# A change to a kernel

A Trainium2 kernel in raw Bass. Each change is traced through the code before it is run; then its result is given, and at the end why.

## The inputs

From the reference program:

~~~python
D_MODEL = 1024
BATCH = 1
SEQ = 256
DEPTH = 2
EPS = 1e-6
ROPE_THETA = 10000.0
NEG_INF = -1e30
D_FF = 2816
N_BRANCH = 3
MIX_WIDTH = 512
MLA_HEADS = 8
MLA_Q_RANK = 256
MLA_KV_RANK = 128
MLA_NOPE = 64
MLA_ROPE = 32
MLA_V = 64
MLA_QK = MLA_NOPE + MLA_ROPE
ATTN_BLOCK_Q = 128
GDN_HEADS = 4
GDN_DK = 128
GDN_DV = 128
GDN_CONV = 4
GDN_CHUNK = 64
MOBA_HEADS = 8
MOBA_DH = 64
MOBA_BLOCK = 256
MOBA_TOPK = 3
MOBA_QCHUNK = 64
IN_SPLITS = (
    MLA_Q_RANK,
    MLA_KV_RANK,
    MLA_ROPE,
    GDN_HEADS * GDN_DK,
    GDN_HEADS * GDN_DK,
    GDN_HEADS * GDN_DV,
    GDN_HEADS,
    GDN_HEADS,
    GDN_HEADS * GDN_DV,
    3 * MOBA_HEADS * MOBA_DH,
    N_BRANCH * D_MODEL,
)
D_IN = sum(IN_SPLITS)
SC_GROUPS = 8
SC_WIDTH = 512
SC_WIDTH_CONV = 3
CF_GROUPS = 8
CF_WIDTH = 512
CF_WIDTH_CONV = 31
EV_IN = 3 * SC_WIDTH + 2 * CF_WIDTH
EV_OUT_IN = SC_WIDTH + CF_WIDTH
LRU_HEADS = 8
LRU_WIDTH = 512
LRU_BLOCK = LRU_WIDTH // LRU_HEADS
LRU_CONV = 4
LRU_C = 8.0
def setup_inputs(seed=0):
    out = dict(first_inputs(seed))
    for name, value in second_inputs(seed + 1).items():
        if name != "x":
            out[name + "_2"] = value
    return out
def setup_inputs(seed=0):
    import zlib
    import numpy as np
    out = dict(_drawn_inputs(seed))
    spreads = {}
    factors = {'ffa_norm': 2.938,
     'mla_cq_norm': 8.0,
     'mla_ckv_norm': 8.0,
     'mla_q_norm': 8.0,
     'mla_k_norm': 8.0,
     'gdn_out_norm': 4.845,
     'moba_q_norm': 8.0,
     'moba_k_norm': 8.0,
     'ffb_norm': 3.761,
     'ev_cf_conv_b_2': 20.542,
     'ev_cf_ln_g_2': 21.388,
     'ev_cf_ln_b_2': 64.0,
     'od_lru_conv_b_2': 200.0,
     'od_lru_ba_2': 200.0,
     'od_lru_bx_2': 200.0,
     'od_q_norm_g_2': 143.672,
     'od_k_norm_g_2': 154.743,
     'ffn_conv_b_2': 64.0,
     'mix_norm_g_2': 2.86,
     'ffn_norm_g_2': 8.0,
     'od_lru_wa_2': 47.504,
     'od_lru_wx_2': 29.104,
     'od_lru_lam_2': 48.304,
     'od_lru_conv_w_2': 8.0}
    for name, (base, spread) in spreads.items():
        noise = np.random.default_rng([zlib.crc32(name.encode()), seed]).standard_normal(out[name].shape)
        drawn = base * np.exp(spread * noise) if base else spread * noise
        out[name] = jnp.asarray(drawn.astype(out[name].dtype))
    for name, factor in factors.items():
        out[name] = (out[name] * factor).astype(out[name].dtype)
    return out
~~~

## The kernel

This version passes the check below. Parts that the changes do not touch are left out, as marked.

~~~python
from contextlib import ExitStack
import numpy as np
import concourse.bass as bass
from concourse import mybir
F32 = mybir.dt.float32
F32R = mybir.dt.float32r
ACT = mybir.ActivationFunctionType
ALU = mybir.AluOpType
AX = mybir.AxisListType
PART = 128
TOK = 256
TT = TOK // PART
DM = 1024
KC = DM // PART
FF = 2816
FT = FF // PART
DEPTH = 2
EPS = 1e-6
NEG = -1e30
UC = 1024
# ... lines 21 to 26 stand in the diff
QR, KVR = 256, 128
GH, GD, GK = 4, 128, 4
CFK, SCK = 31, 3
POOL_TAPS = 9
PE_TAPS = 7
DVE_TAPS = CFK - POOL_TAPS - PE_TAPS
DG, DH, DD = 3, 4, 64
DW = DG * DH * DD
# ... lines 35 to 41 stand in the diff
    def run(name, count):
        nonlocal n
        at[name] = n
        n += count
    for l in range(DEPTH):
        run(("ffa", l), 3 * FT)
# ... lines 48 to 69 left out
def order():
# ... lines 71 to 76 left out
    def ffn(key):
# ... lines 78 to 103 left out
STREAM, POS = order()
# ... lines 105 to 111 left out
HALVED, N_HALVED = columns(
# ... lines 113 to 115 left out
WHOLE, N_WHOLE = columns(
# ... lines 117 to 121 left out
CONST, N_CONST = columns(
    [("ident", 128), ("tri", 128), ("m0", 128), ("m0t", 128), ("mt", (LEVELS - 1) * 128), ("causal", 128),
     ("cosm", TT * 32), ("sinm", TT * 32), ("cosl", TT * 16), ("sinl", TT * 16)])
LATE, N_LATE = columns([("dneg", 9 * 128), ("wa", 512), ("wx", 512)])
# ... lines 126 to 142 left out
    for step, band in ((1, j >= i), (4, (i - j) % 4 == 0), (16, (i - j) % 16 == 0)):
# ... lines 144 to 162 left out
        self.sem, self.steps, self.done = sem, {s: n for n, s in enumerate(steps)}, 0
# ... lines 164 to 187 left out
def build(nc, stream, params, consts, late_in, x_in, out):
    with ExitStack() as ctx:
        def sb(name, shape, dt=F32):
            return ctx.enter_context(nc.sbuf_tensor(name, shape, dt))
        def sem(name):
            return ctx.enter_context(nc.semaphore(name))
# ... lines 194 to 200 left out
        par = sb("par", [PART, N_HALVED + N_WHOLE])
        con = sb("con", [PART, N_CONST])
        ones = sb("ones", [PART, PART])
        nhalf = sb("nhalf", [PART, 64])
        sc = sb("sc", [PART, 512])
# ... lines 206 to 208 left out
        ps = ctx.enter_context(nc.psum_tensor("ps", [PART, 8, 512], F32))
        raw_loaded = [sem(f"raw_loaded{i}") for i in range(RAW)]
        params_loaded, gain_loaded, stored = sem("params_loaded"), sem("gain_loaded"), sem("stored")
# ... lines 212 to 217 stand in the diff
        lo_copied, gu_added = sem("lo_copied"), sem("gu_added")
        x_ready, sq_ready, stat_ready, var_ready = sem("x_ready"), sem("sq_ready"), sem("stat_ready"), sem("var_ready")
        rs_ready, diag_ready, bc_ready = sem("rs_ready"), sem("diag_ready"), sem("bc_ready")
        hn_ready, h_hi_ready, h_ready = sem("hn_ready"), sem("h_hi_ready"), sem("h_ready")
        gate_act, gu_ready, gu_hi_ready, gu_split = sem("gate_act"), sem("gu_ready"), sem("gu_hi_ready"), sem("gu_split")
        conv_in, conv_used = sem("conv_in"), sem("conv_used")
        dve_chain, act_chain, pool_chain = sem("dve_chain"), sem("act_chain"), sem("pool_chain")
        loop_chain = sem("loop_chain")
        cb_ready, conv_ready, silu_th = sem("cb_ready"), sem("conv_ready"), sem("silu_th")
        z_th, zs_ready, m_ready, gate_evac = sem("z_th"), sem("zs_ready"), sem("m_ready"), sem("gate_evac")
        scores_ready, nmax_ready, exp_done, p_ready = sem("scores_ready"), sem("nmax_ready"), sem("exp_done"), sem("p_ready")
        pt_ps, pt_ready, o_ready, o_hi, o_split = sem("pt_ps"), sem("pt_ready"), sem("o_ready"), sem("o_hi"), sem("o_split")
        merge_read, mix_ready, mix_hi, mix_split = sem("merge_read"), sem("mix_ready"), sem("mix_hi"), sem("mix_split")
        pe_ev = [Events(sem("pe_step"), PE_STEPS)]
        dve_ev = [Events(sem("dve_step"), DVE_STEPS)]
        act_ev = [Events(sem("act_step"), ACT_STEPS)]
        pool_ev = [Events(sem("pool_step"), POOL_STEPS)]
        PE, DV, AC, PO = pe_ev[0], dve_ev[0], act_ev[0], pool_ev[0]
# ... lines 236 to 239 left out
        cf_th, sc_copy, pair_read, b_read = sem("cf_th"), sem("sc_copy"), sem("pair_read"), sem("b_read")
        lru_copy, dil_copy = sem("lru_copy"), sem("dil_copy")
# ... lines 242 to 254 left out
        def half(name, i=0, n=1):
            lo, _ = HALVED[name]
            return par[:, lo + i:lo + i + n]
        def whole(name, i=0, n=1):
            lo, _ = WHOLE[name]
# ... lines 260 to 264 left out
        def bank(b, lo=0, hi=512):
            return ps[:, b, lo:hi]
        def flat(ap):
            return ap.rearrange("p a b -> p (a b)")
        def over(ap, n):
            return ap.unsqueeze(2).broadcast_to([PART, ap.shape[1], n])
        def each(ap, n):
            return ap.unsqueeze(1).broadcast_to([PART, n, ap.shape[1]])
        def reg(lo, *dims):
            n = int(np.prod(dims))
            v = arena[:, lo:lo + n]
            return v if len(dims) == 1 else v.rearrange("p (a b) -> p a b", b=dims[-1])
# ... lines 277 to 323 left out
        gflat = gates[:, :, :].rearrange("p a b -> p (a b)")
        late = gflat[:, 0:N_LATE]
# ... lines 326 to 331 stand in the diff
        csb = reg(3400, 4, TOK)
        ysc = reg(4500, 4, TOK)
        o2 = reg(5600, 8, TOK)
# ... lines 335 to 338 left out
        lx = reg(0, 4, TOK + LK - 1)
        lg = reg(1040, 4, TOK)
        xc = reg(2064, 4, TOK)
        qkv = reg(3088, TT, 3 * DW)
# ... lines 343 to 354 left out
        def _(sp):
            g0 = N_HALVED + WHOLE["ffa", 0][0]
            sp.dma_start(par[:, g0:g0 + KC], params[:, g0:g0 + KC]).then_inc(gain_loaded, 16)
            for i in range(2):
# ... lines 359 to 365 stand in the diff
            def load_ffn(n0):
# ... lines 367 to 374 stand in the diff
                        sp.wait_ge(split_ready, 3 * r + u - RAW + 1)
                        sp.dma_start(raw[:, u % RAW, :], stream[bass.ds(3 * r + u + shift, 1)].rearrange("o p n -> (o p) n")
# ... lines 377 to 384 left out
            for c in range(KC):
                sp.wait_ge(x_ready, 8 * (NORMS - 1) + c + 1)
                sp.dma_start(out[:, c, :], x[:, c, :]).then_inc(stored, 16)
            sp.wait_ge(stored, 16 * KC)
            sp.wait_ge(late_loaded, 16)
        @block.scalar
        def _(act):
            chain = [0]
            def link(ins):
                chain[0] += 1
                ins.then_inc(act_chain, 1)
                act.wait_ge(act_chain, chain[0])
            def split(u, j=0):
                if u >= UNITS:
                    return
                act.wait_ge(raw_loaded[u % RAW], 16 * (u // RAW + 1 + 2 * j))
                if u >= SLOTS:
                    act.wait_ge(unit_used, u - SLOTS + 1 + 6 * j)
                nc.scalar.activation(w_hi[:, u % SLOTS, :], raw[:, u % RAW, :], ACT.Copy).then_inc(hi_ready, 1)
            def norm(t):
                for c in range(KC):
                    act.wait_ge(x_ready, 8 * (t - 1) + c + 1)
                    nc.scalar.activation(tmp[:, c, :], x[:, c, :], ACT.Square).then_inc(sq_ready, 1)
                for c in range(KC):
                    act.wait_ge(hn_ready, 8 * before(t) + c + 1)
                    nc.scalar.activation(a_hi[:, c, :], tmp[:, c, :], ACT.Copy).then_inc(h_hi_ready, 1)
            def ffn_norm(t, gain):
                def high(c):
                    nc.scalar.activation(a_hi[:, c, :], x[:, c, :], ACT.Copy, scale=whole(gain, c)).then_inc(h_hi_ready, 1)
                def square(c):
                    nc.scalar.activation(tmp[:, c, :], x[:, c, :], ACT.Square).then_inc(sq_ready, 1)
                if t == 0:
                    act.dma_start(raw[:, 0, :], stream[0]).then_inc(raw_loaded[0], 16)
                    for i in range(2, KC // 2):
                        act.dma_start(x[:, 2 * i:2 * i + 2, :], x_in[:, 2 * i:2 * i + 2, :]).then_inc(x_loaded[i], 16)
                    act.wait_ge(consts_set, 1)
                    nc.scalar.activation(sc[:, 0:1], ones[:, 0:1], ACT.Copy)
# ... lines 422 to 433 stand in the diff
                    act.wait_ge(x_ready, 8 * (t - 1) + c + 1)
                    high(c)
                for c in range(KC):
                    square(c)
            def gating(F, p, j=0):
                act.wait_ge(gs_ready, F + 1 + 2 * j)
                nc.scalar.activation(th2[:, p, :], gus[:, p, 0:TOK], ACT.Tanh, scale=0.5).then_inc(gate_act, 1)
            def low_half(p, u_end, j=0):
                act.wait_ge(unit_used, u_end + 6 * j)
                nc.scalar.activation(glo, ps[:, 4 + 2 * p:6 + 2 * p, TOK:512], ACT.Copy).then_inc(lo_copied, 1)
            def gu_high(F, p, used, j=0):
                act.wait_ge(gu_ready, F + 1 + 2 * j)
                if used:
                    act.wait_ge(unit_used, used + 6 * j)
                nc.scalar.activation(a_hi[:, 8 + p, :], gu2[:, p, :], ACT.Copy).then_inc(gu_hi_ready, 1)
            def ffn(n0, F0, conv=False):
# ... lines 450 to 469 left out
                    return [n0 + 3 * f - 2 + i for i in range(3)]
                if n0 == POS["ffa", 1]:
# ... lines 472 to 477 stand in the diff
                    tile(3, three(3), j)
# ... lines 479 to 481 left out
            def gate_tile(l, i):
                act.wait_ge(unit_used, gate_at(l, i) + 1)
                nc.scalar.activation(gates[:, i, :], bank(6 + i % 2, 0, TOK), ACT.Tanh, scale=0.5).then_inc(gate_evac, 1)
            def exp_scores(g, scale, rs=None):
                p = g % 2
                by = (lambda e, tt: scale) if rs is None else (lambda e, tt: rs[:, 8 * tt + 2 * (g % 4) + e:8 * tt + 2 * (g % 4) + e + 1])
                neg, sums, _, _ = pair_stats(p)
                act.wait_ge(nmax_ready, g + 1)
                for e in range(2):
                    nc.scalar.activation(Pb[p][:, e, 0:128], bank(e, 0, 128), ACT.Exp, bias=neg[:, e:e + 1], scale=by(e, 0),
                                         accum_out=sums[:, e:e + 1])
                    i = nc.scalar.activation(Pb[p][:, e, 128:384], bank(e, 128, 384), ACT.Exp, bias=neg[:, 2 + e:3 + e],
                                             scale=by(e, 1), accum_out=sums[:, 2 + e:3 + e])
# ... lines 495 to 521 left out
            def mixer(l):
# ... lines 523 to 537 left out
                for p in range(6):
# ... lines 539 to 542 left out
                    for q in range(2):
                        c = 2 * p + q
                        i = nc.scalar.activation(y[:, c, :], bank((2 + p) % 6, q * TOK, (q + 1) * TOK), ACT.Copy,
                                                 scale=half(("gconv", l), GK * c + GK - 1))
# ... lines 547 to 549 left out
                    if p == 4:
# ... lines 551 to 555 left out
                        for f in range(3):
                            i = nc.scalar.activation(a_hi[:, 8 + f, :], bank(6 + f // 2, (f % 2) * TOK, (f % 2 + 1) * TOK), ACT.Copy,
                                                     scale=whole(("cgain", l), f))
# ... lines 559 to 668 left out
            def even():
# ... lines 670 to 672 left out
                def products(count):
                    for n in range(tap[0], min(tap[0] + count, 4 * POOL_TAPS)):
                        i, k = 2 * (n // (2 * POOL_TAPS)) + n % 2, CFK - POOL_TAPS + n % (2 * POOL_TAPS) // 2
                        act.wait_ge(pair_read, i + 1)
                        if n >= 8:
                            act.wait_ge(part_sum, n - 7)
                        nc.scalar.activation(tapped[:, n % 8, :], ub[:, i, k:k + TOK], ACT.Copy,
                                             scale=half("cfconv", CFK * i + k)).then_inc(tap_ready, 1)
                    tap[0] += count
                def diagonals(i):
                    for k in range(PE_TAPS):
                        e = nc.scalar.activation(wdiag[:, PE_TAPS * i + k, :], ident, ACT.Copy,
                                                 scale=half("cfconv", CFK * i + DVE_TAPS + k))
# ... lines 686 to 692 stand in the diff
                        diagonals(i)
                for i in range(4):
                    u = n0 + 8 + 2 * i
                    split(u + AHEAD); split(u + 1 + AHEAD)
                    act.wait_ge(unit_used, u + 2)
                    nc.scalar.activation(csb[:, i, :], bank((4, 5, 0, 1)[i], 0, TOK), ACT.Copy).then_inc(sc_copy, 1)
# ... lines 699 to 716 left out
                for p in range(2):
                    act.wait_ge(*DV2.at(0, f"yb{p}"))
                    nc.scalar.activation(flat(lnth[:, 2 * p:2 * p + 2, :]), flat(cf[:, 2 * p:2 * p + 2, :]), ACT.Tanh
                                         ).then_inc(*AC2.sig(0, f"lnth{p}"))
                split(e0 + 2 + AHEAD)
                for p in range(2):
                    act.wait_ge(*DV2.at(0, f"o2_{p}"))
                    nc.scalar.activation(a_hi[:, 12 + 2 * p:14 + 2 * p, :], o2[:, 4 + 2 * p:6 + 2 * p, :], ACT.Copy
# ... lines 725 to 727 left out
            def odd():
                n0 = POS["lru_in"]
# ... lines 730 to 738 stand in the diff
                act.wait_ge(lru_copy, 4)
                nc.scalar.activation(gin, lg, ACT.Square).then_inc(*AC2.sig(0, "lgsq"))
# ... lines 741 to 743 left out
                        split(d0 + i + AHEAD)
                def dil_evac(i):
# ... lines 746 to 752 stand in the diff
                dil_split(0, 1, 2, 3)
                dil_evac(0)
                act.wait_ge(*DV2.at(0, "gin"))
                nc.scalar.activation(gin, gin, ACT.Tanh, scale=0.7978845608028654).then_inc(*AC2.sig(0, "gth"))
# ... lines 757 to 762 left out
                for i in range(4):
                    q = nc.scalar.activation(thr[:, i, :], bank(6 + i // 2, (i % 2) * TOK, (i % 2 + 1) * TOK), ACT.Tanh,
                                             scale=0.5, bias=half("lru_ba", i))
# ... lines 766 to 768 left out
                for i in range(4):
                    q = nc.scalar.activation(thi[:, i, :], bank(4 + i // 2, (i % 2) * TOK, (i % 2 + 1) * TOK), ACT.Tanh,
                                             scale=0.5, bias=half("lru_bx", i))
# ... lines 772 to 789 left out
                def d_exps(h):
# ... lines 791 to 793 left out
                    for g in range(DG):
                        rs = [drs["q"][:, 12 * j + DH * g + h:12 * j + DH * g + h + 1] for j in range(TT)]
                        nc.scalar.activation(Pd[p][:, g, 0:128], bank(3 * p + g, 0, 128), ACT.Exp, bias=s[:, 0:1],
                                             scale=rs[0], accum_out=s[:, 2 + g:3 + g])
                        q = nc.scalar.activation(Pd[p][:, g, 128:384], bank(3 * p + g, 128, 384), ACT.Exp, bias=s[:, 1:2],
                                                 scale=rs[1], accum_out=s[:, 5 + g:6 + g])
# ... lines 800 to 822 left out
            def d_turned(h):
                act.wait_ge(d_ptps, h + 1)
                nc.scalar.activation(PTd[h % 2], ps[:, 3 * (h % 2):3 * (h % 2) + 3, 0:384], ACT.Copy).then_inc(d_pt, 1)
            def d_high(pair):
                act.wait_ge(d_o, pair + 1)
                nc.scalar.activation(a_hi[:, 12 + pair, :], bank(6 + pair, 0, TOK), ACT.Copy).then_inc(d_hi, 1)
            t, F = 0, 0
            for l in range(DEPTH):
                ffn_norm(t, ("ffa", l)); t += 1
                ffn(POS["ffa", l], F); F += FT
                act.wait_ge(params_loaded, 32)
                norm(t); t += 1
                mixer(l)
                ffn_norm(t, ("ffb", l)); t += 1
                ffn(POS["ffb", l], F); F += FT
# ... lines 838 to 844 stand in the diff
        @block.gpsimd
        def _(pool):
# ... lines 847 to 852 left out
            def norm(t):
                pool.wait_ge(var_ready, t + 1)
                rsqrt(sc[:, 4:6], sc[:, 2:4]).then_inc(rs_ready, 1)
# ... lines 856 to 905 left out
        def _(dve):
# ... lines 907 to 914 left out
            def link(ins):
                need(tick(ins))
            V.memset(ones[:], 1.0).then_inc(consts_set, 1)
            def split(u, j=0):
                if u >= UNITS:
                    return
                dve.wait_ge(hi_ready, u + 1 + 6 * j)
                V.tensor_tensor(w_lo[:, u % SLOTS, :], raw[:, u % RAW, :], w_hi[:, u % SLOTS, :], ALU.subtract
                                ).then_inc(split_ready, 1)
            def update(t, units, factor, gain=None):
                for c in range(KC):
                    if c < KC - 2:
                        dve.wait_ge(bank_done, 3 * (t - 1) + c // 2 + 1)
                    else:
                        dve.wait_ge(unit_used, units)
                    V.scalar_tensor_tensor(x[:, c, :], bank(c // 2, (c % 2) * TOK, (c % 2 + 1) * TOK), factor, x[:, c, :],
                                           ALU.mult, ALU.add).then_inc(x_ready, 1)
                if gain:
# ... lines 933 to 940 stand in the diff
            def variance(t, b=6):
                dve.wait_ge(stat_ready, t + 1)
                V.tensor_scalar(sc[:, 2:4], bank(b, 0, 2), 1.0 / DM, EPS, ALU.mult, ALU.add).then_inc(var_ready, 1)
            def scales(t):
                dve.wait_ge(rs_ready, t + 1)
                V.tensor_scalar(diag[:, 0:128], ident, sc[:, 4:5], None, ALU.mult)
                V.tensor_scalar(diag[:, 128:256], ident, sc[:, 5:6], None, ALU.mult).then_inc(diag_ready, 1)
                dve.wait_ge(bc_ready, t + 1)
            def gained_low(t, c, gain):
# ... lines 950 to 953 left out
                else:
                    dve.wait_ge(x_ready, 8 * (t - 1) + c + 1)
                V.scalar_tensor_tensor(a_lo[:, c, :], x[:, c, :], whole(gain, c), a_hi[:, c, :], ALU.mult, ALU.subtract
                                       ).then_inc(h_ready, 1)
            def norm(t, gain):
                variance(t)
                scales(t)
                def low(c):
                    dve.wait_ge(h_hi_ready, 8 * t + c + 1)
                    V.tensor_tensor(a_lo[:, c, :], tmp[:, c, :], a_hi[:, c, :], ALU.subtract).then_inc(h_ready, 1)
                for c in range(KC):
                    V.scalar_tensor_tensor(tmp[:, c, :], x[:, c, :], whole(gain, c), bank(7, 0, TOK), ALU.mult, ALU.mult
                                           ).then_inc(hn_ready, 1)
                    if c >= 2:
# ... lines 968 to 973 stand in the diff
                                each(rrow, 2), ALU.mult).then_inc(gs_ready, 1)
            def added(p, W, j=0):
                dve.wait_ge(lo_copied, W + 2 * j)
                V.tensor_tensor(gus[:, p, :].rearrange("p (a b) -> p a b", b=TOK), ps[:, 4 + 2 * p:6 + 2 * p, 0:TOK], glo, ALU.add
                                ).then_inc(gu_added, 1)
            def scaled(F, p, j=0):
                v = gus[:, p, :].rearrange("p (a b) -> p a b", b=TOK)
                dve.wait_ge(gu_added, wide_tiles(F) + 2 * j)
                V.tensor_tensor(v, v, each(rrow, 2), ALU.mult).then_inc(gs_ready, 1)
# ... lines 983 to 992 left out
            def ffn(n0, F0, t, conv=False):
# ... lines 994 to 1020 left out
                    return [n0 + 3 * f - 2 + i for i in range(3)]
                if n0 == POS["ffa", 1]:
# ... lines 1023 to 1031 stand in the diff
                with dve.Fori(0, (FT - 4) // 2) as j:
                    tile(2, three(2), j)
# ... lines 1034 to 1058 left out
            def score_max(g, scale, rs=None):
                neg, _, mx, _ = pair_stats(g % 2)
# ... lines 1061 to 1072 left out
            def normalise(g):
                p = g % 2
                _, sums, _, rec = pair_stats(p)
# ... lines 1076 to 1150 left out
            def mixer(l):
# ... lines 1152 to 1166 left out
                beta, sp, g = sc[:, 104:112], sc[:, 232:240], sc[:, 240:248]
# ... lines 1168 to 1315 left out
                step = [0]
# ... lines 1317 to 1415 left out
            def even():
# ... lines 1417 to 1419 left out
                link(V.memset(cx[:, :, 0:SCK - 1], 0.0))
                last = [0, 0]
                def taps(lo, hi):
                    for n in range(lo, min(hi, 4 * DVE_TAPS)):
                        pair, k, q = n // (2 * DVE_TAPS), n % (2 * DVE_TAPS) // 2, n % 2
                        i = 2 * pair + q
                        w = half("cfconv", CFK * i + k)
                        if k == 0:
                            dve.wait_ge(pair_read, i + 1)
                            last[q] = tick(V.tensor_scalar(cf[:, i, :], ub[:, i, 0:TOK], w, whole("cfbias", i), ALU.mult, ALU.add))
                        else:
# ... lines 1431 to 1444 stand in the diff
                        split(u + AHEAD)
                        u += 1
# ... lines 1447 to 1454 stand in the diff
                    for k in range(SCK):
                        for i in (2 * q, 2 * q + 1):
                            w = whole("scconv", SCK * i + k)
                            if k == 0:
                                dve.wait_ge(pair_read, 5 + i)
                                n[i] = tick(V.tensor_scalar(ysc[:, i, :], cx[:, i, 0:TOK], w, None, ALU.mult))
                            else:
                                need(n[i])
                                n[i] = tick(V.scalar_tensor_tensor(ysc[:, i, :], cx[:, i, k:k + TOK], w, ysc[:, i, :], ALU.mult, ALU.add))
# ... lines 1464 to 1471 stand in the diff
                                    ALU.subtract).then_inc(*DV2.sig(0, f"ysc_lo{q}"))
                split(b0 + AHEAD)
                taps(step, 4 * DVE_TAPS)
# ... lines 1475 to 1477 left out
                link(V.tensor_tensor(flat(cf), flat(cf), flat(cfp), ALU.add))
                dve.wait_ge(*PE2.at(0, "cfps"))
                for p in range(2):
                    v = flat(cf[:, 2 * p:2 * p + 2, :])
# ... lines 1482 to 1516 left out
                for p in range(2):
                    dve.wait_ge(*AC2.at(0, f"lnth{p}"))
                    V.scalar_tensor_tensor(flat(o2[:, 4 + 2 * p:6 + 2 * p, :]), flat(lnth[:, 2 * p:2 * p + 2, :]), 1.0,
                                           flat(cf[:, 2 * p:2 * p + 2, :]), ALU.add, ALU.mult).then_inc(*DV2.sig(0, f"o2_{p}"))
                for p in range(2):
                    dve.wait_ge(*AC2.at(0, f"o2_hi{p}"))
                    V.tensor_tensor(a_lo[:, 12 + 2 * p:14 + 2 * p, :], o2[:, 4 + 2 * p:6 + 2 * p, :], a_hi[:, 12 + 2 * p:14 + 2 * p, :],
# ... lines 1524 to 1526 left out
            def odd():
                n0 = POS["lru_in"]
# ... lines 1529 to 1539 stand in the diff
                            for i in (2 * q, 2 * q + 1):
                                w = whole("lruconv", LK * i + k)
                                if k == 0:
                                    n[i] = tick(V.tensor_scalar(xc[:, i, :], lx[:, i, 0:TOK], w, whole("lrubias", i), ALU.mult, ALU.add))
                                    continue
                                need(n[i])
                                e = V.scalar_tensor_tensor(xc[:, i, :], lx[:, i, k:k + TOK], w, xc[:, i, :], ALU.mult, ALU.add)
                                if (k, i) == (LK - 1, 3):
# ... lines 1548 to 1556 left out
                sp = sc[:, 296:300]
# ... lines 1558 to 1632 left out
                V.scalar_tensor_tensor(flat(thi), flat(gin), 0.5, flat(tqb), ALU.mult, ALU.mult).then_inc(*DV2.sig(0, "ylru"))
# ... lines 1634 to 1641 left out
                V.tensor_tensor(a_lo[:, 12 + pair, :], bank(6 + pair, 0, TOK), a_hi[:, 12 + pair, :], ALU.subtract).then_inc(d_lo, 1)
            split(0)
# ... lines 1644 to 1651 stand in the diff
            for l in range(DEPTH):
                t += 1
                ffn(POS["ffa", l], F, t - 1); F += FT
                if l == 0:
                    dve.wait_ge(params_loaded, 32)
                    V.tensor_scalar(par[:, 0:N_HALVED], par[:, 0:N_HALVED], 0.5, None, ALU.mult).then_inc(halved, 1)
                    dve.wait_ge(halved, 1)
                update(t, POS["ffa", l] + 3 * FT, 1.0)
                norm(t, ("mix", l)); t += 1
                mixer(l)
# ... lines 1662 to 1675 stand in the diff
                return nc.tensor.matmul(o, a, b, start=start, stop=stop, **k)
            def ffn_stat(t):
                if t == 0:
                    pe.wait_ge(consts_set, 1)
                    pe.wait_ge(consts_loaded, 16)
                for q in range(2):
                    pe.wait_ge(sq_sum, 2 * FFN_NORMS.index(t) + q + 1)
                    for j in range(TT):
                        i = mm(bank(5, j, j + 1), ssum[:, q, 128 * j:128 * j + 128], ones[:, 0:1], start=(q == 0 and j == 0),
                               stop=(q == 1), skip_group_check=True)
                i.then_inc(stat_ready, 1)
            def ffn_spread(t):
                pe.wait_ge(diag_ready, t + 1)
                mm(bank(5, 0, TOK), ones[:], diag[:]).then_inc(bc_ready, 1)
            def norm(t):
                for c in range(KC):
                    pe.wait_ge(sq_ready, 8 * t + c + 1)
                    for j in range(TT):
                        i = mm(bank(6, j, j + 1), tmp[:, c, 128 * j:128 * j + 128], ones[:, 0:1], start=(c == 0 and j == 0),
                               stop=(c == KC - 1), skip_group_check=True)
                i.then_inc(stat_ready, 1)
                pe.wait_ge(diag_ready, t + 1)
                mm(bank(7, 0, TOK), ones[:], diag[:]).then_inc(bc_ready, 1)
            def fm(u, o, j=0, t=None, middle=None):
                s = u % SLOTS
                pe.wait_ge(split_ready, u + 1 + 6 * j)
                for k in range(KC):
                    if t is not None:
                        pe.wait_ge(h_ready, 8 * t + k + 1)
                    if middle and k == KC // 2:
                        middle()
                    w = slice(k * 128, (k + 1) * 128)
                    mm(o, w_hi[:, s, w], a_hi[:, k, :], start=(k == 0), stop=False)
                    mm(o, w_hi[:, s, w], a_lo[:, k, :], start=False, stop=False)
                    i = mm(o, w_lo[:, s, w], a_hi[:, k, :], start=False, stop=(k == KC - 1))
                i.then_inc(unit_used, 1)
# ... lines 1712 to 1719 left out
            def fm_pair(u, b, t):
                s = [(u + q) % SLOTS for q in range(2)]
                o = [bank(b, q * TOK, (q + 1) * TOK) for q in range(2)]
                for k in range(KC):
                    w = slice(k * 128, (k + 1) * 128)
                    pe.wait_ge(h_hi_ready, 8 * t + k + 1)
                    for q in range(2):
                        if k == 0:
                            pe.wait_ge(split_ready, u + q + 1)
                        mm(o[q], w_hi[:, s[q], w], a_hi[:, k, :], start=(k == 0 and q == 0), stop=False, skip_group_check=True)
                        mm(o[q], w_lo[:, s[q], w], a_hi[:, k, :], start=False, stop=False, skip_group_check=True)
                for k in range(KC):
                    w = slice(k * 128, (k + 1) * 128)
                    pe.wait_ge(h_ready, 8 * t + k + 1)
                    for q in range(2):
                        i = mm(o[q], w_hi[:, s[q], w], a_lo[:, k, :], start=False, stop=(k == KC - 1), skip_group_check=True)
                        if k == KC - 1:
                            i.then_inc(unit_used, 1)
# ... lines 1738 to 1749 left out
            def tm(u, b, cols, kts, k0, first, last, t=None, banks=None, c0=0):
                s = u % SLOTS
                pe.wait_ge(split_ready, u + 1)
                step = UC // kts
# ... lines 1754 to 1765 left out
                q.then_inc(unit_used, 1)
            def ffn(n0, F0, t):
                def gate_up(f, u, j=0):
# ... lines 1769 to 1773 left out
                    else:
                        fm(u, bank(4 + 2 * p, 0, TOK))
                        fm(u + 1, bank(4 + 2 * p, TOK, 512))
                def down(f, u, first, last, j=0):
                    pe.wait_ge(gu_split, F0 + f + 1 + 2 * j)
                    km(u, 8 + f % 2, first, last, j)
# ... lines 1780 to 1789 stand in the diff
                    gate_up(3, n0 + 7, j)
                    down(1, n0 + 9, False, False, j)
# ... lines 1792 to 1866 left out
            def mixer(l, t):
# ... lines 1868 to 2057 left out
                    branch_unit(l, 8 + dp)
                for k in range(KC):
# ... lines 2060 to 2072 stand in the diff
                    o = bank(2 + i // 2, (i % 2) * TOK, (i % 2 + 1) * TOK)
                    for k in range(PE_TAPS):
# ... lines 2075 to 2077 left out
                def b_unit(i):
                    fm(n0 + 16 + i, bank(6 + i // 2, (i % 2) * TOK, (i % 2 + 1) * TOK))
                b_unit(0)
                b_unit(1)
                pe.wait_ge(pair_read, 8)
# ... lines 2083 to 2088 left out
                for c in range(4):
                    pe.wait_ge(*AC2.at(0, f"lnsq{c // 2}"))
                    for j in range(TT):
                        e = mm(bank(5, j, j + 1), tmp[:, c, 128 * j:128 * j + 128], ones[:, 0:1], start=(c == 0 and j == 0),
# ... lines 2093 to 2097 left out
                mm(bank(4, 0, TOK), ones[:], diag[:]).then_inc(*PE2.sig(0, "lnbc"))
# ... lines 2099 to 2101 left out
                km(POS["ev_out"] + 3, 11, False, False)
                for k in range(4, 8):
# ... lines 2104 to 2112 stand in the diff
                    for n in range(first, first + count):
                        if i < 4:
# ... lines 2115 to 2120 stand in the diff
                pe.wait_ge(*DV2.at(0, "dgcol"))
                dil_units(1)
                pe.wait_ge(lru_copy, 4)
# ... lines 2124 to 2126 left out
                pe.wait_ge(dil_copy, 2)
                for name, b, step in (("wa", 6, "r"), ("wx", 4, "i")):
# ... lines 2129 to 2131 left out
                    e.then_inc(*PE2.sig(0, step))
# ... lines 2133 to 2183 left out
                pe.wait_ge(dil_copy, 5)
# ... lines 2185 to 2196 left out
            for l in range(DEPTH):
                ffn(POS["ffa", l], F, t); F += FT; t += 1
                norm(t)
# ... lines 2200 to 2206 stand in the diff
    import concourse.bacc as bacc
    from concourse.bass_utils import run_bass_kernel_spmd as run
    a = {k: np.asarray(v) for k, v in inputs.items()}
    stream = np.zeros((UNITS, PART, UC), np.float32)
    def fm(u, w):
        n = w.shape[1] // 128
        stream[u:u + n] = w.reshape(8, 128, n, 128).transpose(2, 1, 0, 3).reshape(n, 128, UC)
# ... lines 2214 to 2218 left out
    def ffn(u, gate, up, down):
# ... lines 2220 to 2257 left out
    params = np.zeros((PART, N_HALVED + N_WHOLE), np.float32)
# ... lines 2259 to 2264 left out
    taps = lambda v: np.swapaxes(feat(v), 1, 2).reshape(128, -1)
# ... lines 2266 to 2288 left out
    con, late = constants()
    for name, k in (("wa", "od_lru_wa_2"), ("wx", "od_lru_wx_2")):
        lo, _ = LATE[name]
# ... lines 2292 to 2302 left out
~~~

## The check

Each version is built for the chip and then run in the instruction-level simulator with its race detector on. The run must end, and the outputs must be finite and agree with the reference within bounds. A version can fail by a data race, a semaphore race, a deadlock, NaN or inf, wrong values, a read of memory that it has not written, or a refusal by the build. The simulator fills memory that was never written with NaN and refuses most reads of bytes that still belong to an earlier tile.

## Change 1, to the kernel above

~~~diff
--- before.py
+++ after.py
@@ -21,6 +21,7 @@
 RAW = 3
 SLOTS = 6
 AHEAD = SLOTS - 1
+WARM = 16
 MH, MD = 8, 64
 LH, LN, LR, LV = 8, 64, 32, 64
 LD = LN + LR
@@ -35,7 +36,8 @@
 LK = 4
 SMALL = QR + KVR + LR + 2 * GH
 LEVELS = 7
-FFN_NORMS = (0, 2, 3, 5, 7, 9)
+FFN_NORMS = (0, 2, 3, 5, 6, 7, 8, 9)
+EVEN_NORM, ODD_NORM = 6, 8
 FFN_UNITS = (("ffa", 0), ("ffb", 0), ("ffa", 1), ("ffb", 1), ("ffn", 0), ("ffn", 1))
 def plan():
     at, n = {}, 0
@@ -212,6 +214,7 @@
         x_loaded = [sem(f"x_loaded{i}") for i in range(KC // 2)]
         bank_done = sem("bank_done")
         consts_set, halved = sem("consts_set"), sem("halved")
+        ev_scaled = sem("ev_scaled")
         hi_ready, split_ready, unit_used = sem("hi_ready"), sem("split_ready"), sem("unit_used")
         consts_loaded = sem("consts_loaded")
         sq_sum, rrow_ready, gs_ready = sem("sq_sum"), sem("rrow_ready"), sem("gs_ready")
@@ -326,6 +329,7 @@
         dneg = late[:, 0:9 * 128].rearrange("p (a b) -> p a b", b=3 * 128)
         gr = lambda lo, *d: (gflat[:, lo:lo + int(np.prod(d))] if len(d) == 1 else
                              gflat[:, lo:lo + int(np.prod(d))].rearrange("p (a b) -> p a b", b=d[-1]))
+        rtok, rtok2 = reg(12400, TOK), reg(12656, TOK)
         ub = reg(0, 4, TOK + CFK - 1)
         cf = reg(1152, 4, TOK)
         cx = reg(2304, 4, TOK + SCK - 1)
@@ -359,7 +363,6 @@
                 sp.dma_start(x[:, 2 * i:2 * i + 2, :], x_in[:, 2 * i:2 * i + 2, :]).then_inc(x_loaded[i], 16)
             sp.dma_start(raw[:, 1, :], stream[1]).then_inc(raw_loaded[1], 16)
             sp.dma_start(raw[:, 2, :], stream[2]).then_inc(raw_loaded[2], 16)
-            sp.dma_start(con[:], consts).then_inc(consts_loaded, 16)
             def load(u):
                 sp.wait_ge(split_ready, u - RAW + 1)
                 sp.dma_start(raw[:, u % RAW, :], stream[STREAM[u]]).then_inc(raw_loaded[u % RAW], 16)
@@ -367,8 +370,7 @@
                 for u in range(max(n0, RAW), n0 + 4):
                     load(u)
                 if n0 == 0:
-                    sp.dma_start(par[:, 0:g0], params[:, 0:g0]).then_inc(params_loaded, 16)
-                    sp.dma_start(par[:, g0 + KC:], params[:, g0 + KC:]).then_inc(params_loaded, 16)
+                    sp.dma_start(con[:], consts).then_inc(consts_loaded, 16)
                 with sp.Fori(0, FT - 2) as r:
                     for i, shift in enumerate((1, 1, -2)):
                         u = n0 + 4 + i
@@ -422,12 +424,14 @@
                     split(0)
                     act.wait_ge(gain_loaded, 16)
                     for c in range(KC):
+                        if c == KC // 2:
+                            split(1)
                         act.wait_ge(x_loaded[c // 2], 16)
                         high(c)
-                    split(1)
+                    split(2)
                     for c in range(KC):
                         square(c)
-                    for u in range(2, AHEAD):
+                    for u in range(3, AHEAD):
                         split(u)
                     return
                 for c in range(KC):
@@ -472,6 +476,10 @@
                     split(n0 - 1 + AHEAD)
                 split(n0 + AHEAD); split(n0 + 1 + AHEAD)
                 tile(0, [])
+                if n0 == 0:
+                    g0 = N_HALVED + WHOLE["ffa", 0][0]
+                    act.dma_start(par[:, 0:g0], params[:, 0:g0]).then_inc(params_loaded, 16)
+                    act.dma_start(par[:, g0 + KC:], params[:, g0 + KC:]).then_inc(params_loaded, 16)
                 tile(1, [n0 + 2, n0 + 3])
                 with act.Fori(0, (FT - 4) // 2) as j:
                     tile(2, three(2), j)
@@ -686,7 +694,7 @@
                     e.then_inc(*AC2.sig(0, f"diag{i}"))
                 for i in range(4):
                     split(n0 + 2 * i + AHEAD); split(n0 + 2 * i + 1 + AHEAD)
-                    act.wait_ge(unit_used, n0 + 2 * i + 2)
+                    act.wait_ge(ev_scaled, i + 1)
                     nc.scalar.activation(lnth[:, i, :], bank(i, TOK, 512), ACT.Tanh, scale=0.5).then_inc(cf_th, 1)
                     products((0, 2, 4, 4)[i])
                     if i < 2:
@@ -730,9 +738,6 @@
                 split(n0 - 1 + AHEAD)
                 for q in range(4):
                     split(n0 + 2 * q + AHEAD); split(n0 + 2 * q + 1 + AHEAD)
-                    act.wait_ge(unit_used, n0 + 2 * q + 2)
-                    o = lx[:, 2 * q:2 * q + 2, LK - 1:] if q < 2 else lg[:, 2 * q - 4:2 * q - 2, :]
-                    nc.scalar.activation(o, bank(q).rearrange("p (a b) -> p a b", b=TOK), ACT.Copy).then_inc(lru_copy, 1)
                 act.wait_ge(*DV2.at(0, "lamz"))
                 link(nc.scalar.activation(sc[:, 288:292], sc[:, 284:288], ACT.Abs))
                 nc.scalar.activation(sc[:, 292:296], sc[:, 288:292], ACT.Exp, scale=-1.0).then_inc(*AC2.sig(0, "spe"))
@@ -746,7 +751,10 @@
                     g, n = DIL_ORDER[i], 4 if i < 4 else 2
                     act.wait_ge(unit_used, d0 + 4 * i + n)
                     b, w = (4, 6, 0, 6, 6)[i], 128 * n
-                    nc.scalar.activation(qkv[:, :, 512 * g:512 * g + w], ps[:, b:b + 2, 0:w], ACT.Copy).then_inc(dil_copy, 1)
+                    act.wait_ge(rs_ready, ODD_NORM + 1)
+                    for j in range(TT):
+                        e = nc.scalar.activation(qkv[:, j, 512 * g:512 * g + w], ps[:, b + j, 0:w], ACT.Copy, scale=sc[:, 4 + j:5 + j])
+                    e.then_inc(dil_copy, 1)
                 def squares(i, copied):
                     act.wait_ge(dil_copy, copied)
                     nc.scalar.activation(dsq[i], dil[i], ACT.Square).then_inc(*AC2.sig(0, i + "sq"))
@@ -838,7 +846,7 @@
             act.wait_ge(x_ready, 8 * (t - 1) + 8)
             act.dma_start(late, late_in).then_inc(late_loaded, 16)
             for i, mix in enumerate((even, odd)):
-                norm(t); t += 1
+                ffn_norm(t, ("mix2", i)); t += 1
                 mix()
                 ffn_norm(t, ("ffn2", i)); t += 1
                 ffn(POS["ffn", i], F, conv=True); F += FT
@@ -933,8 +941,10 @@
                     for c in range(KC):
                         gained_low(t, c, gain)
                     square_sums(t)
-            def square_sums(t):
+            def square_sums(t, between=None):
                 for q in range(2):
+                    if q and between:
+                        split(between)
                     dve.wait_ge(sq_ready, 8 * t + 4 * q + 4)
                     V.tensor_reduce(ssum[:, q, :], tmp[:, 4 * q:4 * q + 4, :].rearrange("p c t -> p t c"), AX.X, ALU.add
                                     ).then_inc(sq_sum, 1)
@@ -968,6 +978,15 @@
                         low(c - 2)
                 low(KC - 2)
                 low(KC - 1)
+            def token_scales(t, n0):
+                split(n0 + AHEAD)
+                variance(t, 5)
+                split(n0 + 1 + AHEAD)
+                scales(t)
+                V.tensor_copy(rtok, bank(5, 0, TOK)).then_inc(rrow_ready, 1)
+                dve.wait_ge(rrow_ready, FFN_NORMS.index(t) + 1)
+            def pairwise(v):
+                return v.rearrange("p (a b) -> p a b", b=TOK)
             def scaled_narrow(p, u_end):
                 dve.wait_ge(unit_used, u_end)
                 V.tensor_tensor(gus[:, p, :].rearrange("p (a b) -> p a b", b=TOK), bank(4 + 2 * p).rearrange("p (a b) -> p a b", b=TOK),
@@ -1023,9 +1042,12 @@
                     split(n0 - 1 + AHEAD)
                 split(n0 + AHEAD)
                 variance(t, 5)
-                split(n0 + 1 + AHEAD)
+                if t:
+                    split(n0 + 1 + AHEAD)
                 scales(t)
                 V.tensor_copy(rrow, bank(5, 0, TOK)).then_inc(rrow_ready, 1)
+                if t == 0:
+                    split(n0 + 1 + AHEAD)
                 dve.wait_ge(rrow_ready, FFN_NORMS.index(t) + 1)
                 tile(0, [])
                 tile(1, [n0 + 2, n0 + 3])
@@ -1431,14 +1453,21 @@
                             need(last[q])
                             last[q] = tick(V.scalar_tensor_tensor(cf[:, i, :], ub[:, i, k:k + TOK], w, cf[:, i, :], ALU.mult, ALU.add))
                 step, EARLY, MEAN = 0, 7, 4
+                token_scales(EVEN_NORM, n0)
+                link(V.tensor_tensor(rtok2, rtok, rtok, ALU.mult))
                 for i in range(4):
-                    split(n0 + 2 * i + AHEAD); split(n0 + 2 * i + 1 + AHEAD)
+                    if i:
+                        split(n0 + 2 * i + AHEAD); split(n0 + 2 * i + 1 + AHEAD)
+                    dve.wait_ge(unit_used, n0 + 2 * i + 2)
+                    V.tensor_tensor(pairwise(bank(i)), pairwise(bank(i)), each(rtok, 2), ALU.mult).then_inc(ev_scaled, 1)
+                    if i >= 2:
+                        taps(step, step + EARLY)
+                        step += EARLY
                     dve.wait_ge(cf_th, i + 1)
                     V.scalar_tensor_tensor(ub[:, i, CFK - 1:], lnth[:, i, :], 1.0, bank(i, 0, TOK), ALU.add, ALU.mult
                                            ).then_inc(pair_read, 1)
-                    if i >= 1:
-                        taps(step, step + EARLY)
-                        step += EARLY
+                taps(step, step + EARLY)
+                step += EARLY
                 for i in range(4):
                     u = n0 + 8 + 2 * i
                     for _ in range(2):
@@ -1447,8 +1476,8 @@
                         taps(step, step + MEAN)
                         step += MEAN
                     dve.wait_ge(sc_copy, i + 1)
-                    V.tensor_tensor(cx[:, i, SCK - 1:], csb[:, i, :], bank((4, 5, 0, 1)[i], TOK, 512), ALU.mult
-                                    ).then_inc(pair_read, 1)
+                    link(V.tensor_tensor(cx[:, i, SCK - 1:], csb[:, i, :], bank((4, 5, 0, 1)[i], TOK, 512), ALU.mult))
+                    V.tensor_tensor(cx[:, i, SCK - 1:], cx[:, i, SCK - 1:], rtok2, ALU.mult).then_inc(pair_read, 1)
                 n = [0] * 4
                 b0, e0 = n0 + 16, POS["ev_out"]
                 def short_taps(q):
@@ -1464,8 +1493,8 @@
                 def short_out(q):
                     dve.wait_ge(unit_used, b0 + 2 + 2 * q)
                     need(n[2 * q + 1])
-                    V.tensor_tensor(flat(o2[:, 2 * q:2 * q + 2, :]), flat(ysc[:, 2 * q:2 * q + 2, :]), bank(6 + q), ALU.mult
-                                    ).then_inc(b_read, 1)
+                    link(V.tensor_tensor(flat(o2[:, 2 * q:2 * q + 2, :]), flat(ysc[:, 2 * q:2 * q + 2, :]), bank(6 + q), ALU.mult))
+                    V.tensor_tensor(o2[:, 2 * q:2 * q + 2, :], o2[:, 2 * q:2 * q + 2, :], each(rtok, 2), ALU.mult).then_inc(b_read, 1)
                 def short_low(q):
                     dve.wait_ge(*AC2.at(0, f"ysc_hi{q}"))
                     V.tensor_tensor(a_lo[:, 8 + 2 * q:10 + 2 * q, :], o2[:, 2 * q:2 * q + 2, :], a_hi[:, 8 + 2 * q:10 + 2 * q, :],
@@ -1529,11 +1558,16 @@
                 split(n0 - 1 + AHEAD)
                 link(V.memset(lx[:, :, 0:LK - 1], 0.0))
                 V.tensor_scalar(sc[:, 284:288], whole("lam", 0, 4), -1.0, None, ALU.mult).then_inc(*DV2.sig(0, "lamz"))
+                token_scales(ODD_NORM, n0)
                 V.tensor_tensor(diag[:, 0:DD], whole("dilq", 0, DD), whole("dilk", 0, DD), ALU.mult)
                 V.tensor_tensor(diag[:, DD:2 * DD], whole("dilq", 0, DD), whole("dilk", 0, DD), ALU.mult).then_inc(*DV2.sig(0, "dg"))
                 n = [0] * 4
                 for q in range(4):
-                    split(n0 + 2 * q + AHEAD); split(n0 + 2 * q + 1 + AHEAD)
+                    if q:
+                        split(n0 + 2 * q + AHEAD); split(n0 + 2 * q + 1 + AHEAD)
+                    dve.wait_ge(unit_used, n0 + 2 * q + 2)
+                    o = lx[:, 2 * q:2 * q + 2, LK - 1:] if q < 2 else lg[:, 2 * q - 4:2 * q - 2, :]
+                    V.tensor_tensor(o, pairwise(bank(q)), each(rtok, 2), ALU.mult).then_inc(lru_copy, 1)
                     if q < 2:
                         dve.wait_ge(lru_copy, q + 1)
                         for k in range(LK):
@@ -1644,8 +1678,9 @@
             for c in range(KC):
                 gained_low(0, c, ("ffa", 0))
             split(1)
-            square_sums(0)
-            for u in range(2, AHEAD):
+            split(2)
+            square_sums(0, 3)
+            for u in range(4, AHEAD):
                 split(u)
             dve.wait_ge(consts_loaded, 16)
             t, F = 0, 0
@@ -1662,14 +1697,14 @@
                 update(t, POS["out", l] + 8, 0.5, ("ffb", l))
                 t += 1
                 ffn(POS["ffb", l], F, t - 1); F += FT
-                update(t, POS["ffb", l] + 3 * FT, 1.0, None if l else ("ffa", l + 1))
+                update(t, POS["ffb", l] + 3 * FT, 1.0, ("mix2", 0) if l else ("ffa", l + 1))
             for i, (mix, end) in enumerate(((even, POS["ev_out"] + 8), (odd, POS["od_out"] + 6))):
-                norm(t, ("mix2", i)); t += 1
+                t += 1
                 mix()
                 update(t, end, 1.0, ("ffn2", i))
                 t += 1
                 ffn(POS["ffn", i], F, t - 1, conv=True); F += FT
-                update(t, POS["ffn", i] + 3 * FT, 1.0)
+                update(t, POS["ffn", i] + 3 * FT, 1.0, None if i else ("mix2", 1))
         @block.tensor
         def _(pe):
             def mm(o, a, b, start=True, stop=True, **k):
@@ -1780,10 +1815,18 @@
                 if t:
                     fm_pair(n0, 4, t)
                 else:
+                    pe.wait_ge(consts_set, 1)
+                    for _ in range(WARM):
+                        mm(bank(7, 0, 128), ones[:], ones[:])
                     fm(n0, bank(4, 0, TOK), 0, t)
                     fm(n0 + 1, bank(4, TOK, 512))
-                fm(n0 + 2, bank(6, 0, TOK), middle=lambda: ffn_stat(t))
-                fm(n0 + 3, bank(6, TOK, 512), middle=lambda: ffn_spread(t))
+                    fm(n0 + 2, bank(6, 0, TOK))
+                    ffn_stat(t)
+                    fm(n0 + 3, bank(6, TOK, 512))
+                    ffn_spread(t)
+                if t:
+                    fm(n0 + 2, bank(6, 0, TOK), middle=lambda: ffn_stat(t))
+                    fm(n0 + 3, bank(6, TOK, 512), middle=lambda: ffn_spread(t))
                 gate_up(2, n0 + 4)
                 down(0, n0 + 6, True, False)
                 with pe.Fori(0, (FT - 4) // 2) as j:
@@ -2060,13 +2103,17 @@
                     pe.wait_ge(mix_split, 4 * l + k // 2 + 1)
                     km(POS["out", l] + k, k, k == 0, k == KC - 1)
             def even(t):
+                head = {3: lambda: ffn_stat(t), 4: lambda: ffn_spread(t)}
                 n0 = POS["ev_in"]
-                for i in range(8):
+                fm_pair(n0, 0, t)
+                for i in range(1, 8):
                     b = (0, 1, 2, 3, 4, 5, 0, 1)[i]
+                    if i == 5:
+                        pe.wait_ge(rrow_ready, FFN_NORMS.index(t) + 1)
                     if i >= 6:
                         pe.wait_ge(pair_read, i - 5)
                     for q in range(2):
-                        fm(n0 + 2 * i + q, bank(b, q * TOK, (q + 1) * TOK), 0, t if i == 0 and q == 0 else None)
+                        fm(n0 + 2 * i + q, bank(b, q * TOK, (q + 1) * TOK), middle=head.get(2 * i + q))
                 for i in range(4):
                     pe.wait_ge(*AC2.at(0, f"diag{i}"))
                     pe.wait_ge(pair_read, 4)
@@ -2104,9 +2151,11 @@
                     pe.wait_ge(*DV2.at(0, f"o2_lo{(k - 4) // 2}"))
                     km(POS["ev_out"] + k, 8 + k, False, k == 7)
             def odd(t):
+                head = {3: lambda: ffn_stat(t), 4: lambda: ffn_spread(t)}
                 n0 = POS["lru_in"]
-                for i in range(8):
-                    fm(n0 + i, bank(i // 2, (i % 2) * TOK, (i % 2 + 1) * TOK), 0, t if i == 0 else None)
+                fm_pair(n0, 0, t)
+                for i in range(2, 8):
+                    fm(n0 + i, bank(i // 2, (i % 2) * TOK, (i % 2 + 1) * TOK), middle=head.get(i))
                 d0 = POS["dil_in"]
                 def dil_units(i, first=0, count=4):
                     b = (4, 6, 0, 6, 6)[i]
@@ -2115,6 +2164,7 @@
                             tm(d0 + 4 * i + n, b, 512, 2, 2 * n, n == 0, n == 3)
                         else:
                             tm(d0 + 16 + n, b, 256, 4, 4 * n, n == 0, n == 1)
+                pe.wait_ge(rrow_ready, FFN_NORMS.index(t) + 1)
                 pe.wait_ge(*DV2.at(0, "dg"))
                 nc.tensor.transpose(bank(6, 0, 128), diag[:, 0:128], ident).then_inc(*PE2.sig(0, "dgT"))
                 dil_units(0)
@@ -2200,7 +2250,6 @@
                 mixer(l, t); t += 1
                 ffn(POS["ffb", l], F, t); F += FT; t += 1
             for i, mix in enumerate((even, odd)):
-                norm(t)
                 mix(t); t += 1
                 ffn(POS["ffn", i], F, t); F += FT; t += 1
 def kernel(**inputs):
~~~

### Trace

1. Hunks in order.
- Constants: `WARM = 16`; `FFN_NORMS` gains 6 and 8; `EVEN_NORM, ODD_NORM = 6, 8`.
- Semaphore `ev_scaled`; arena views `rtok`, `rtok2` at 12400 and 12656.
- SP: the `con` load moves behind `load(3)`. The `par` loads move to ACT after `tile(0, [])`.
- ACT at t=0: the splits are reordered.
- ACT even: Tanh waits on `ev_scaled`. ACT odd: the `lru_copy` copies go, and `dil_evac` becomes two scaled copies.
- ACT loop: `ffn_norm(t, ("mix2", i))` replaces `norm`.
- DVE: `square_sums(between)`, `token_scales`, `pairwise`, reordered splits at t=0, in-place scaling of banks 0 to 3 in even, a second multiply on `cx` and `o2`, and the lru copies with scaling in odd.
- DVE loop: `update` gains `("mix2", 0)` and `("mix2", 1)`; `norm` goes.
- PE: 16 warm matmuls in bank 7. In even and odd, `fm_pair(n0, 0, t)` into bank 0, with stat and spread in bank 5 and waits on `rrow_ready`; the `norm(t)` call goes.

2. Norm numbering. Norms run ffa0=0, mix0=1, ffb0=2, ffa1=3, mix1=4, ffb1=5, even=6, ffn0=7, odd=8, ffn1=9. Their indices in the new tuple are 0 to 7 in execution order, and `token_scales` and `ffn` each add one `rrow_ready`. `sq_sum` gains two per such norm, matching `2 * FFN_NORMS.index(t) + q + 1`. `before(t)` is in lines left out, and its only printed caller is `norm`, now used for t=1 and 4. The counts agree.

3. Start of the kernel. Does the later `con` load stall anything? SP issues `load(3)` after `split_ready >= 1`, then `con`. DVE's `split(0)` needs only raw 0, so `con` is reached. `split(4)` on DVE needs a load from the `Fori`, which follows `con` on SP; nothing there waits for `con`. ACT splits 0,1,2,3,4 in order and so does DVE (0, 1, 2, then 3 between the sums, then 4). PE's unit 2 needs `split_ready` 3, and `ffn_stat` needs `sq_sum` 2, which follows `split(3)`; the ACT split of 3 comes after the squares and needs no `unit_used`. Unit 6 on ACT needs `unit_used` 1, which PE reaches after units 0 and 1. No cycle appears. The warm matmuls read `ones` after `consts_set`, and their bank 7 results are next overwritten by PE itself.

4. The `par` loads. `halved` on DVE waits `params_loaded, 32`, and ACT waits for it before the mixer. The ffa0 gain columns are loaded separately, by `gain_loaded`. Each load is still counted as 16 of 32, so this closes.

5. Even, head. PE: `fm_pair` fills bank 0 with units n0 and n0+1; units n0+2 and n0+3 go to bank 1 with stat in the middle of n0+3; spread falls in the middle of n0+4. DVE's `token_scales` splits n0+5 and n0+6, whose ACT halves need `unit_used` n0 and n0+1, already done. `V.tensor_copy(rtok, bank(5, 0, TOK))` follows `bc_ready`, and PE refills bank 5 at i=5 only after `rrow_ready` 6+... index 4, value 5. Ordered.

6. Even, scaling. For i=0, DVE waits `unit_used` n0+2, multiplies bank 0 in place (one PSUM input, fp32 output, legal), and raises `ev_scaled` to 1. ACT's Tanh waits for 1 and raises `cf_th`; DVE waits `cf_th` 1, then reads the bank. For i=3 the same holds with bank 3. PE rewrites bank 0 at i=6 after `pair_read` 1. The `cx` product takes a link before the second multiply, as does `o2`. The Trainium skill's VectorE page warns that a same-engine read-after-write needs a semaphore; the links supply it.

7. Does bank 0 still hold the residual sum when `fm_pair(n0, 0, t)` starts? The update reads it in two halves: `V.scalar_tensor_tensor(x[:, c, :], bank(c // 2, (c % 2) * TOK, (c % 2 + 1) * TOK), ...)`, so c=0 reads columns 0:256 and c=1 reads 256:512. In `ffn`, `fm_pair` uses bank 4, which the update never reads. Here it is bank 0.
For even, t=6: PE waits `h_hi_ready` 49, from ACT's `high(0)`. ACT passed `act.wait_ge(x_ready, 8 * (t - 1) + 8)`, that is 48, before the `late` load. All eight update reads are then complete, so even closes.

8. For odd, t=8, that wait is not repeated; it stands before the loop. ACT runs `ffn_norm(8, ("mix2", 1))`: for c=0 it waits `x_ready` 57, the increment of the c=0 update alone, and `high(0)` raises `h_hi_ready` to 65. PE, k=0: `pe.wait_ge(h_hi_ready, 8 * t + k + 1)` is 65, then `split_ready` n0+1 for q=0 and n0+2 for q=1, then `mm(o[1], ...)` writes bank 0 columns 256:512.
The DVE read by c=1 of those same bytes increments `x_ready` to 58, which neither ACT's `high(0)` nor PE has waited for.

9. Could `split_ready` order it? DVE's `odd` opens with `split(n0 - 1 + AHEAD)`, unit n0+4, and splits go in unit order, so n0 and n0+1 were split earlier. `update` contains no split except in `square_sums` with `between`, not passed here. They therefore precede the update on DVE and say nothing about c=1. The previous `norm(t)` on PE waited on `sq_ready` and `diag_ready`, which follow every update; that chain is gone. Lines of ACT's ffn are left out, but nothing printed after them waits for x of norm 8 beyond 57. The `h_ready` waits come in the second loop, after the writes.
Also q=0, columns 0:256, is a TensorE write in the bank that DVE is reading: the skill's PSUM page says any two engines on one bank and quadrant collide, at disjoint columns too.

10. Remaining odd places. The lru copies by DVE wait `unit_used` and `rtok`; bank 5 is refilled by `dil_units(0)` after `rrow_ready` 7. `diag` is rewritten after `bc_ready`, so spread has read it. `sc[:, 4:6]` is read by ACT after `rs_ready` 9; the next write is norm 9, later. Whether arena 12400 to 12912 is free in even and odd lies in lines left out.

11. Weighing. Counts, hangs and operand rules close. The fault is in odd: PE's first writes to bank 0 and DVE's c=1 update read of bank 0 have no ordering path. On likely timing the DVE read may finish first, since ACT's copy takes about as long, so values could come out right; the race detector is expected to report the missing order. Forecast: data race.

Verdict before the run: it fails with a data race (chance of passing: 17 in 100).

### Result

The version failed with a data race.

~~~text
PsumBankConflict: PSUM bank conflict (core 0): PE WRITE(ps) and the earlier DVE READ(ps) both use PSUM bank 0, partitions 0-31, and nothing orders them: the earlier instruction is DVE instruction #1954 and engine PE is only synchronized with DVE instructions through #1953.
Prior Instruction I-6204 : DVE TensorScalarPtr wait:S[bank_done]>=22 out=[dt.float32@x_set+256:[[2048, 128], [1, 256]]] in=[dt.float32@ps_set+256:[[4096, 128], [1, 256]], 1, dt.float32@x_set+256:[[2048, 128], [1, 256]]] op0=AluOpType.mult reverse0=False op1=AluOpType.add reverse1=False apply_transpose=False is_tensor_scalar_addr=False is_scalar_tensor_tensor=True is_tensor_tensor_scan=False negate_second_output=False  update:S[x_ready]++1
Current Instruction I-14571 :  PE Matmult wait:S[split_ready]>=517 out=[dt.float32@ps_set:[[4096, 128], [1, 256]]] in=[dt.float32r@a_both_set:[[10240, 128], [1, 256]], dt.float32r@w_hi_set:[[6144, 128], [1, 128]]] start_tensor_calc=True stop_tensor_calc=False tile_size=(128, 128) tile_position=(0, 0) 
~~~

## Trying a fix

Step 8 of the trace found this fault. `bank_done` 22 is 3 * 7 + 0 + 1, so t = 8; columns 256:512 make DVE #1954 the c = 1 update read. PE knows DVE only through #1953 when it writes bank 0 columns 0:256, the collision that step 9 names.

~~~diff
--- before.py
+++ after.py
@@ -2154,4 +2154,5 @@
                 head = {3: lambda: ffn_stat(t), 4: lambda: ffn_spread(t)}
                 n0 = POS["lru_in"]
+                pe.wait_ge(x_ready, 8 * (t - 1) + 2)
                 fm_pair(n0, 0, t)
                 for i in range(2, 8):
~~~

The wait for `x_ready` 58 puts both update reads of bank 0 before PE's first write. Banks 1 to 3 come after the `h_ready` waits, which follow every update. DVE reaches 58 without new PE work, so no cycle arises, and even is already ordered by the wait for 48. The remaining risk is a later fault in odd, such as an arena overlap of `rtok` in lines left out. Chance of passing: 82 in 100.

The patched version passed the check.

The run confirms that PE's wait for `x_ready` 58 closes the race and that no other fault shows in odd; the patched version was not run on a chip. The patch cures the fault and gives up only an early start of PE against the c = 1 update. The passing run also bears out that even needs no wait of its own. There the order rests on ACT's wait for 48 before the `late` load.

## Why change 1 failed

The Trainium skill's PSUM page sets the rule: two engines must be kept apart by bank and quadrant, not by address, so disjoint columns do not help.

Before the change, `norm(t)` on PE waited for `sq_ready` of every chunk, and so for every update read, before the first matmul of `odd(t)`. The change took that call out of PE's loop, where it stood ahead of `mix(t)`, and let the first write to bank 0 follow the first chunk's `h_hi_ready` alone.

Not run on a chip: the PSUM page says such overlap raises `PSUM_COLLISION` and can return wrong data, and nothing in the code prevents the overlap, so a chip is exposed too.

The trace in hindsight. Steps 8 and 9 decided it. Step 8 led with the q=1 write, "bank 0 columns 256:512"; the message names the q=0 write, which step 9 gave as colliding.

Step 3 is false in "Unit 6 on ACT needs `unit_used` 1, which PE reaches after units 0 and 1": `fm(n0, ...)` alone brings it to 1, after unit 0.

Step 7's closing of even stands on 48 against 42 needed, and the passing run agrees. Step 9 partly rested on ACT and DVE ffn lines left out; the message settles that nothing there orders the pair. Its words "nothing printed after them waits for x of norm 8 beyond 57" hold only up to `high(0)`: `high(1)` waits for 58, but PE's first write does not wait for `high(1)`. Step 11's remark that ACT's copy "takes about as long" was a guess. Step 10's doubt about the arena at 12400 was left open; the patched version keeps those views and passes.

To carry over. When a change removes waits that covered every chunk and lets a matmul start after the first chunk, check that every earlier access by another engine to the destination PSUM bank, in the quadrants written, is ordered before that first write. Disjoint columns do not replace that order.
